# A change to a kernel

A Trainium2 kernel in raw Bass. Each change is traced through the code before it is run; then its result is given, and at the end why.

## The inputs

From the reference program:

~~~python
D_MODEL = 1024
BATCH = 1
SEQ = 512
DEPTH = 1
N_Q_HEADS = 8
N_KV_HEADS = 2
GROUP = N_Q_HEADS // N_KV_HEADS
HEAD_DIM = 64
ROT_DIM = HEAD_DIM // 4
ROPE_THETA = 500000.0
WINDOW = 128
ATTN_BLOCK = 128
ATTN_WIDTH = N_Q_HEADS * HEAD_DIM
KV_WIDTH = N_KV_HEADS * HEAD_DIM
HGRN_HEADS = 4
HGRN_KEY_DIM = 128
HGRN_VAL_DIM = 128
HGRN_KEY_WIDTH = HGRN_HEADS * HGRN_KEY_DIM
HGRN_WIDTH = HGRN_HEADS * HGRN_VAL_DIM
HGRN_CHUNK = 64
IN_SIZES = (ATTN_WIDTH, KV_WIDTH, KV_WIDTH,
            HGRN_KEY_WIDTH, HGRN_KEY_WIDTH, HGRN_WIDTH, HGRN_WIDTH,
            D_MODEL, D_MODEL)
IN_WIDTH = sum(IN_SIZES)
N_GROUPS = 4
EXPERTS_PER_GROUP = 8
N_EXPERTS = N_GROUPS * EXPERTS_PER_GROUP
TOP_K = 2
EXPERT_FF = 512
MOE_BLOCK = 128
NORM_EPS = 1e-6
CHUNK = 64
N_LEFT_CHUNKS = 8
BAND = (N_LEFT_CHUNKS + 1) * CHUNK
D_MIX = D_MODEL
D_ATTN = D_MIX // 2
N_HEADS = D_ATTN // HEAD_DIM
D_POOL = D_MIX - D_ATTN
POOL_WINDOWS = (2, 4, 8, 16)
N_POOL_GROUPS = len(POOL_WINDOWS)
def setup_inputs(seed=0):
    out = dict(first_inputs(seed))
    for name, value in second_inputs(seed + 1).items():
        if name != "x":
            out[name + "_2"] = value
    return out
def setup_inputs(seed=0):
    import zlib
    import numpy as np
    out = dict(_drawn_inputs(seed))
    spreads = {}
    factors = {'q_norm_w': 4.597,
     'k_norm_w': 7.335,
     'attn_sinks': 63.709,
     'hgrn_norm_w': 2.784,
     'b_router_group': 3.224,
     'q_norm_2': 7.971,
     'k_norm_2': 7.968}
    for name, (base, spread) in spreads.items():
        noise = np.random.default_rng([zlib.crc32(name.encode()), seed]).standard_normal(out[name].shape)
        drawn = base * np.exp(spread * noise) if base else spread * noise
        out[name] = __import__('jax').numpy.asarray(drawn.astype(out[name].dtype))
    for name, factor in factors.items():
        out[name] = (out[name] * factor).astype(out[name].dtype)
    return out
~~~

## The kernel

This version passes the check below. Parts that the changes do not touch are left out, as marked.

~~~python
from contextlib import ExitStack
import concourse.bass as bass
from concourse import mybir
ALU = mybir.AluOpType
ACT = mybir.ActivationFunctionType
AX = mybir.AxisListType
F32 = mybir.dt.float32
F32R = mybir.dt.float32r
I32 = mybir.dt.int32
U32 = mybir.dt.uint32
T, D, NB = 512, 1024, 4
EPS = 1e-6
# ... lines 13 to 30 left out
        self.sem, self.by, self.n, self.at, self.known = sem, by, 0, {}, False
# ... lines 32 to 35 left out
        self.at[key] = self.n
# ... lines 37 to 39 left out
class Port:
    def __init__(self, e):
        self.e, self.past = e, {}
    def wait_ge(self, sig, key):
        v = sig.value(key)
        if self.past.get(id(sig), 0) < v:
            self.past[id(sig)] = v
            self.e.wait_ge(sig.sem, v)
# ... lines 48 to 53 left out
class Banks:
    def __init__(self):
        self.held = [False] * 8
        self.at = 0
        self.lo, self.hi = 0, 8
    def span(self, lo, hi):
        self.lo, self.hi, self.at = lo, hi, lo
    def take(self, n=1):
        for _ in range(16):
            b = self.at
            if b % n == 0 and b + n <= self.hi and not any(self.held[b:b + n]):
                break
            self.at = self.at + 1 if self.at + 1 < self.hi else self.lo
        else:
            raise ValueError("no bank is free")
        self.at = b + n if b + n < self.hi else self.lo
        return self.hold(b, n)
# ... lines 71 to 75 left out
    def give(self, b, n=1):
        for i in range(n):
            self.held[b + i] = False
class Unit:
    def __init__(self, key, src, kc, n):
# ... lines 81 to 87 stand in the diff
        self.split = self.taken = 0
        self.spread, self.rounded = False, False
    def split_hi(self):
        self.steps.append(("hi", self.first + self.split))
        self.rounded = True
    def split_lo(self):
        self.steps.append(("lo", self.first + self.split))
        self.split += 1
        self.rounded = False
    def split_to(self, j):
        while self.split < min(j, len(self.units)):
            self.split_hi()
            self.split_lo()
# ... lines 101 to 105 left out
    def take(self, key):
        u = self.taken
        assert self.units[u].key == key, (self.units[u].key, key)
        self.split_to(u + (1 if self.spread else self.nh))
        self.taken += 1
        return self.first + u
# ... lines 112 to 133 left out
    for half in range(2):
# ... lines 135 to 142 left out
INP = [("qa", 0, 512), ("kv", 512, 768), ("qh", 768, 1280), ("gh", 2304, 2816), ("fh", 1280, 1792), ("ih", 1792, 2304),
       ("za0", 2816, 3328), ("za1", 3328, 3840), ("zb0", 3840, 4352), ("zb1", 4352, 4864)]
ZS = ("za0", "za1", "zb0", "zb1")
def make_plan(I):
# ... lines 147 to 158 left out
    p4 = []
# ... lines 160 to 174 left out
def dense_steps(S, feed, key, nu, nbk, order=None):
# ... lines 176 to 199 left out
def norm_steps(name, tb):
    return [("half", name, tb), ("normed", name, tb)]
# ... lines 202 to 204 left out
    for tb in order:
# ... lines 206 to 208 left out
def schedule_mixer1(S, p1):
    feed = Feed(S, p1, 0, 2)
    banks = Banks()
# ... lines 212 to 292 left out
        todo = [(h, lv) for h in range(4) for lv in range(8)]
# ... lines 294 to 317 left out
    main = [dense_steps(S, feed, (n,), 2, 4) for n, _, _ in INP[2:]] + [branch_a()]
# ... lines 319 to 330 left out
        at = S.index(("ev", ("wo", 0), i)) + 1
# ... lines 332 to 341 left out
        at = S.index(("ev", ("wo", 1), i)) + 1
        S[at:at] = follow[i]
def schedule_moe(S, loop):
    banks = Banks()
# ... lines 346 to 368 left out
        for tb in blocks:
# ... lines 370 to 409 left out
def with_opening(tail, opening):
# ... lines 411 to 413 left out
    hi, half, normed, lo = opening[:4]
# ... lines 415 to 423 left out
def first_gate_ffn(S, feed, pre, order):
    key = (pre, "g", 0, 0)
    a, b, c, d = order
    rest = [(0, c), (0, d), (1, c), (1, d)]
# ... lines 428 to 447 left out
    for half in range(2):
        for gi, (a, b) in enumerate(FCUTS):
# ... lines 450 to 472 left out
def schedule_mixer2(S, feed, p4, first4, next_feed):
    banks = Banks()
    out_feed = Feed(S, p4, first4, 4)
# ... lines 476 to 479 left out
    main = [dense_steps(S, feed, ("in2", c), 2, 4) for c in (1, 3, 2)]
    feed.spread = True
    def wo_steps(tb):
        for c in range(2):
            for half in range(2):
                if tb == 0:
                    S.extend({(0, 0): [("turn_rows", "ffn2", 3, 4)], (0, 1): norm_steps("ffn2", 1), (1, 0): [("turn_rows", "ffn2", 2, 6)],
                              (1, 1): [("half", "ffn2", 0)]}.get((c, half), []))
                    if c and half:
                        next_feed.split_to(1)
                S.append(("wo2", tb, c, half))
                yield 1
    def turn(w):
        for j in range(4):
            b = banks.take()
            S.append(("m2_T", w, j, b))
            banks.give(b)
    def turned(n):
        for kb in range(4 - n // 2):
            b = banks.take()
            S.append(("m2_turn", n, kb, b))
            banks.give(b)
    def values(n):
        b = banks.take()
        S.append(("m2_values", n, b))
        banks.give(b)
    def pooled(gi):
# ... lines 507 to 561 stand in the diff
def program(nc, I, out):
    ctx = ExitStack()
    base = (nc.sbuf_base + 127) // 128 * 128
    end = nc.sbuf_usable_end
    KB = 1024
    ring = base
    arena = base + 64 * KB
    def at(name, off, shape, dt=F32):
        n = 4
        for s in shape[1:]:
            n *= s
        o = arena + int(off * KB)
        assert o % 32 == 0 and o + n <= end, (name, off, n, end - arena)
        return nc.alloc_sbuf_tensor_at(name, shape, dt, offset=o)
    with ctx:
        sigs = []
        def sig(name, by=1):
            s = Sig(ctx.enter_context(nc.semaphore(name)), by)
            sigs.append(s)
            return s
        PS = ctx.enter_context(nc.psum_tensor("PS", [128, 8, 512], F32))
        raw = [nc.alloc_sbuf_tensor_at(f"raw{i}", [128, 2048], F32, offset=ring + i * 8 * KB) for i in range(4)]
        hi = [nc.alloc_sbuf_tensor_at(f"hi{i}", [128, 2048], F32R, offset=ring + (4 + i) * 8 * KB) for i in range(2)]
        lo = [nc.alloc_sbuf_tensor_at(f"lo{i}", [128, 2048], F32R, offset=ring + (6 + i) * 8 * KB) for i in range(2)]
# ... lines 586 to 594 left out
        SM = at("SM", 19.25, [128, 176])
        def cst(n):
            o, w = CW[n]
            return C1[:, o:o + w]
        def bc(a, axis, shape):
            return a.unsqueeze(axis).broadcast_to(shape)
# ... lines 601 to 691 left out
        xs_f2 = [at(f"xs{tb}_ffn2", o, [128, D]) for tb, o in enumerate((104, 88, 84, 80))]
        rows = {n: at(f"row_{n}", o, [128, D]) for n, o in (("ffn1", 92), ("n2", 28), ("ffn2", 108))}
        fxh, fxl = at("xh_ffn", 48, [128, 8, T], F32R), at("xl_ffn", 64, [128, 8, T], F32R)
        fth, ftl = at("th_ffn", 80, [128, 11, T], F32R), at("tl_ffn", 102, [128, 11, T], F32R)
        sg4 = [at(f"sg{i}_ffn", 124 + 2 * i, [128, 512]) for i in range(4)]
        xs2 = at("xs2", 32, [128, NB, D])
        xh2, xl2 = at("xh2", 48, [128, 8, T], F32R), at("xl2", 64, [128, 8, T], F32R)
        qn, kn, v2 = (at(n, 80 + 8 * i, [128, NB, 512]) for i, n in enumerate(("qn2", "kn2", "v2")))
        up = at("up", 104, [128, 4, 16 + T])
        q2T, k2T = at("q2T", 112.5, [128, 4, T]), at("k2T", 120.5, [128, 4, T])
        s2 = [at("s2a", 128.5, [128, 4, T]), at("s2b", 40, [128, 4, T])]
# ... lines 703 to 709 stand in the diff
        pTh, pTl = at("pTh", 48, [128, 4, T], F32R), at("pTl", 56, [128, 4, T], F32R)
        a2h, a2l = at("a2h", 64, [128, 4, T], F32R), at("a2l", 72, [128, 4, T], F32R)
        W0 = [at(f"PP{i}", 80 + 2.0625 * i, [128, 16 + T]) for i in range(2)]
        dd = [at(f"dd{i}", 84.25 + 2 * i, [128, T]) for i in range(4)]
        ot = at("ot", 32, [128, NB, D])
        d_first, d_const, d_late, d_out = (sig("d_" + n, 16) for n in ("first", "const", "late", "out"))
        d_x = [sig(f"d_x{i}", 16) for i in range(NB)]
        d_w = [sig(f"d_w{i}", 16) for i in range(12)]
        d_z = [sig(f"d_z{i}", 16) for i in range(2)]
        d_zr = [sig(f"d_zr{i}", 16) for i in range(8)]
# ... lines 720 to 726 stand in the diff
        p_rt, a_rt, v_rt, g_rt = sig("p_route"), sig("a_route"), sig("v_route"), sig("g_route")
        p_m2, a_m2, v_m2, g_m2 = sig("p_mix2"), sig("a_mix2"), sig("v_mix2"), sig("g_mix2")
        class Moe:
            def __init__(self, n, loop):
                self.loop = loop
                self.w = [sig(f"{n}d_w{i}", 16) for i in range(12)] if loop else d_w
                self.p, self.a, self.v = sig(n + "p_moe"), sig(n + "a_moe"), sig(n + "v_moe")
        p1, p2, p3, p4, p5 = make_plan(I)
        U = p1 + p2 + p3 + p4 + p5
        first_moe, first3 = len(p1), len(p1) + len(p2)
# ... lines 737 to 744 stand in the diff
                u = U[first + j]
                r, h = j % len(raws), j % len(his)
                u.raw, u.hi, u.lo = raws[r], his[h], los[h]
                u.raw_free = at_raw[r] if j < len(raws) else split_events(first + j - len(raws))
                u.hl_free = at_hl[h] if j < len(his) else [U[first + j - len(his)].done]
        for group, first, n in ((p1, 0, len(p1)), (p2, first_moe, len(p2)), (p3, first3, len(p3)), (p5, first5, len(p5))):
            for j in range(n):
                key = group[j].key
                ui = sum(1 for q in group[:j] if q.key == key)
                if group is not p2:
                    nbk = 4 if key[0][:3] != "ffn" or key[1] == "d" else (FCUTS[key[3]][1] - FCUTS[key[3]][0]) // 128
                    group[j].done = (p_mm, (key, ui, 0 if key[0] == "ffn2" and key[1] in "gu" and key[2:] == (0, 0) else nbk - 1))
# ... lines 757 to 764 stand in the diff
            return [f(max(u for u in range(first, first + n) if (u - first) % k == i)) for i in range(k)]
        place(0, len(p1), raw[0:3], hi, lo, [[]] * 3, [[]] * 2)
        r1, h1 = ends(0, len(p1), 3, split_events), ends(0, len(p1), 2, lambda u: [U[u].done])
        hg_done = [(v_hg, ("hTl", 3)), (a_at, ("o", 7))]
        z_done = [(d_z[0], 14), (d_z[1], 15)]
        moe_raw = [raw[3], rawx, rawy, *raw[0:3], *rawz, *rawg]
        moe_first = [hg_done + z_done, hg_done, hg_done + z_done + [(p_mm, (("ba", 1), 0, 3))], *r1, h1[0], h1[1], h1[0], h1[1],
                     U[len(p1) - 1].done, U[len(p1) - 1].done]
# ... lines 773 to 788 left out
        before, experts, experts_again, after = [], [], [], []
# ... lines 790 to 810 left out
        def x_ready(port, name, tb, c):
            if name == "n1":
                port.wait_ge(d_x[tb], 0)
            elif name == "ffn1":
                port.wait_ge(main.v, ("x", NP - 1, tb, c))
            elif name == "ffn2":
                port.wait_ge(v_m2, ("x", tb, c))
            else:
                port.wait_ge(v_ev, (("ffn1" if name == "n2" else "ffn2", "d", 1, c), tb))
# ... lines 820 to 824 left out
        def operand(key):
# ... lines 826 to 848 left out
            def ready(port, k, i):
                port.wait_ge(a_norm, ("n1", "h", k))
                port.wait_ge(v_norm, ("n1", "l", k))
# ... lines 852 to 859 left out
        def sp_program(sp):
            e = sp.e
            e.dma_start(C1[:, 0:128], I["c_f32"][:, 0:128]).then_inc(*d_first(0))
            e.dma_start(SM[:, 0:68], I["c_par"]).then_inc(*d_first(1))
            for tb in range(NB):
                e.dma_start(x_sb[:, tb, :], I["x"][0, tb * 128:tb * 128 + 128, :]).then_inc(*d_x[tb](0))
            def load(u, w):
                q = U[u]
                dst = q.raw[:, 0:q.kc * q.n].rearrange("p (k n) -> p k n", k=q.kc)
                e.dma_start(dst, q.src).then_inc(*w[q.slot](u))
            for u in range(3):
                load(u, d_w)
            e.dma_start(C1[:, 128:NC1], I["c_f32"][:, 128:NC1]).then_inc(*d_const(0))
            e.dma_start(M1[:, :], I["c_m1"]).then_inc(*d_const(1))
            e.dma_start(MK[:, :], I["c_mask"]).then_inc(*d_const(2))
            e.dma_start(POS[:, :], I["positions"]).then_inc(*d_const(3))
            e.dma_start(WQK[:, :, :].rearrange("p h d -> p (h d)"),
                        I["qk_norm"].partition_broadcast(128)[:, 0, :]).then_inc(*d_const(4))
            e.dma_start(HNW[:, :], I["hgrn_norm_w"].partition_broadcast(128)[:, 0, :]).then_inc(*d_const(5))
# ... lines 879 to 887 left out
            sp.wait_ge(v_ev, ("h", "ffn2", 1, 10))
            e.dma_start(FNB[:, :], I["final_norm_2"].partition_broadcast(128)[:, 0, :]).then_inc(*d_late(0))
# ... lines 890 to 897 left out
        def sp_again(sp):
            e = sp.e
            for j, q in enumerate(p2):
                u = first_moe + j
                if j >= 12:
# ... lines 903 to 920 stand in the diff
                if c == 0:
                    pool.wait_ge(p_mm, (("zb1",), 1, 3))
                else:
                    pool.wait_ge(v_hg, ("hTl", 3))
                    pool.wait_ge(a_ev, ("z", 0, 7))
# ... lines 926 to 929 left out
            def r_load():
                pool.wait_ge(v_hg, ("hTl", 3))
                e.dma_start(n2p[:, :], I["norm2_w"].rearrange("o (p k) -> p (o k)", k=8)).then_inc(*d_r(0))
                e.dma_start(WR[:, :, :], I["w_router"]).then_inc(*d_r(1))
                e.dma_start(BR[:, :], I["b_router"].partition_broadcast(128)[:, 0, :]).then_inc(*d_r(2))
            def hg_gate():
                pool.wait_ge(a_hg, ("gs", 3))
                pool.wait_ge(d_const, 5)
# ... lines 938 to 944 stand in the diff
            yield None, {}
            def row(name):
                e.dma_start(rows[name][:, :], I[{"ffn1": "ffn1_norm_2", "n2": "mix_norm_2", "ffn2": "ffn2_norm_2"}[name]].partition_broadcast(
                    128)[:, 0, :]).then_inc(*d_row[name](0))
            pool.wait_ge(main.p, ("cols", NP // GP - 1, 7))
# ... lines 950 to 958 stand in the diff
                pool.wait_ge(d_bt, 0)
                e.tensor_tensor(Bt[:, :, 128:256], Bt[:, :, 128:256], bc(cst("cmask"), 1, [128, 8, 128]),
# ... lines 961 to 1002 stand in the diff
        def pool_again(pool):
            pass
        def pe_moe(pe, m, freed, todo):
# ... lines 1006 to 1028 left out
            def loaded(kind, i, h):
                u = first_moe + 12 * i + {"g": 0, "u": 4, "d": 8}[kind] + 2 * h
                for q in range(2):
                    pe.wait_ge(m.w[U[u + q].slot], u + q)
# ... lines 1033 to 1077 left out
        def pe_program(pe):
# ... lines 1079 to 1104 left out
            def turn_hidden(n, i, b):
# ... lines 1106 to 1136 left out
            def ev(key, i):
# ... lines 1138 to 1209 left out
            def hg_sums(h, b):
                pe.wait_ge(a_ev, (("ih",), 3))
# ... lines 1212 to 1273 left out
            pe_moe(pe, main, freed, todo)
            todo.update({"turn_rows": turn_rows, "turn_hidden": turn_hidden})
# ... lines 1276 to 1279 left out
            pe_steps(before + experts)
            yield pe_steps, freed
            def m2_T(w, j, b):
# ... lines 1283 to 1289 stand in the diff
            def m2_scores(n):
                qb, j = 3 - n // 2, n % 2
                W = (qb + 1) * 128
                pe.wait_ge(a_m2, ("T", 1, 3))
                for hh in range(4):
                    taken(4 + hh)
                for hh in range(4):
                    h = 4 * j + hh
                    p0 = (h % 2) * 64
                    x = e.matmul(PS[:, 4 + hh, 0:W], q2T[p0:p0 + 64, h // 2, qb * 128:qb * 128 + 128],
                                 k2T[p0:p0 + 64, h // 2, 0:W], start=True, stop=True)
                    freed[4 + hh] = [(v_m2, ("far" if qb > 1 else "s", n))]
                x.then_inc(*p_m2(("sc", n)))
            def m2_turn(n, kb, b):
                taken(b)
                for hh in range(4):
                    pe.wait_ge(v_m2, ("w", n, hh))
                    x = e.transpose(PS[:, b, hh * 128:hh * 128 + 128], s2[n % 2][:, hh, kb * 128:kb * 128 + 128], ident)
                x.then_inc(*p_m2(("tr", n, kb)))
                freed[b] = [(a_m2, ("P", n, kb))]
            def m2_values(n, b):
                qb, j = 3 - n // 2, n % 2
                pe.wait_ge(a_m2, ("P", n, qb))
                pe.wait_ge(a_ev, (("in2", 2), 3))
# ... lines 1314 to 1316 left out
                    o = PS[(h % 2) * 64:(h % 2) * 64 + 64, b, (hh // 2) * 128:(hh // 2) * 128 + 128]
                    for kb in range(qb + 1):
                        x = e.matmul(o, v2[:, kb, h * 64:h * 64 + 64], P2[n % 2][kb][:, hh, :], start=kb == 0, stop=kb == qb)
# ... lines 1320 to 1327 stand in the diff
            def wo2(tb, c, half):
                if half == 0:
                    taken(c)
# ... lines 1331 to 1340 stand in the diff
                    w, t = slice(kk * 512, kk * 512 + 512), slice(tb * 128, tb * 128 + 128)
                    e.matmul(PS[:, c, :], xa[:, kk, t], h[:, w], start=half + kk == 0, stop=False)
                    e.matmul(PS[:, c, :], xa[:, kk, t], l[:, w], start=False, stop=False)
                    x = e.matmul(PS[:, c, :], xb[:, kk, t], h[:, w], start=False, stop=half == 1 and kk == 3)
                x.then_inc(*p_m2(("wo2", tb, c, half)))
                freed[c] = [(v_m2, ("x", tb, c))]
            todo = {"turn_rows": turn_rows, "turn_hidden": turn_hidden, "mm": mm, "ev": ev, "m2_T": m2_T, "m2_scores": m2_scores, "m2_turn": m2_turn,
                    "m2_values": m2_values, "m2_pooled": m2_pooled, "wo2": wo2}
# ... lines 1349 to 1357 left out
        def act_moe(act, m, todo):
            e = act.e
            def cols(g, c, b):
# ... lines 1361 to 1364 left out
                e.activation(XG[g % 2][:, c, :], PS[:, b, :], ACT.Copy, scale=n2p[:, c:c + 1]).then_inc(*m.a(("XG", g, c)))
# ... lines 1366 to 1370 left out
            def turn_h(i, b):
# ... lines 1372 to 1374 left out
                e.copy(HT[:, :, :].rearrange("p j f -> p (j f)"), PS[:, b, :]).then_inc(*m.a(("HT", i)))
            def down(i, b):
# ... lines 1377 to 1380 left out
                for h in range(2):
                    e.activation(YH[:, h, :], PS[:, b + h, :], ACT.Copy, scale=ws[:, i % 8:i % 8 + 1]).then_inc(*m.a(("YH", i, h)))
            todo.update({"cols": cols, "hidden": hidden, "turn_h": turn_h, "down": down})
        def act_program(act):
            e = act.e
            def rounded(u):
# ... lines 1387 to 1391 left out
                e.copy(q.hi[:, 0:w], q.raw[:, 0:w]).then_inc(*a_hi(u))
# ... lines 1393 to 1396 left out
            def normed(name, tb):
# ... lines 1398 to 1403 left out
            def turned(name, tb, b):
                th = NORMS[name][1]
                for h in range(2):
                    act.wait_ge(p_norm, (name, tb, h))
                    if name == "ffn2":
                        act.wait_ge(p_m2, ("wo2", 0, 1, 1))
                    e.copy(th[:, 4 * h:4 * h + 4, tb * 128:tb * 128 + 128],
                           PS[:, b + h, :].rearrange("p (k t) -> p k t", k=4)).then_inc(*a_norm((name, "h", tb, h)))
            def turn_hidden(n, i, b):
                act.wait_ge(p_norm, ("hT", n, i))
                e.copy(fth[:, 0:4, i * 128:i * 128 + 128],
                       PS[:, b, :].rearrange("p (k t) -> p k t", k=4)).then_inc(*a_ev(("hT", n, i)))
# ... lines 1416 to 1423 left out
            def turn(name):
                _, wcol, th, _, _ = NORMS[name]
                for c in range(8):
                    act.wait_ge(d_first, 1)
                    act.wait_ge(p_norm, (name, c))
                    e.activation(th[:, c, :], PS[:, c, :], ACT.Copy, scale=wcol[:, c:c + 1]).then_inc(*a_norm((name, "h", c)))
# ... lines 1430 to 1440 left out
            def ev(key, i):
# ... lines 1442 to 1529 left out
            def hg_gate():
# ... lines 1531 to 1533 left out
                for h in range(4):
                    act.wait_ge(a_ev, (("fh",), h))
# ... lines 1536 to 1540 left out
            def hg_scan(h):
                e.activation(E[h][:, :], bb[:, h, :], ACT.Copy, scale=-1.0, bias=1.0).then_inc(*a_hg(("k", h)))
# ... lines 1543 to 1546 left out
            def hg_tail1(h):
# ... lines 1548 to 1554 left out
                e.activation(TK[:, :], TK[:, :], ACT.Exp, scale=-1.0).then_inc(*a_hg(("TK", h)))
                e.activation(eb[:, :], bv[:, :, 127], ACT.Exp).then_inc(*a_hg(("eb", h)))
            def at_high():
                act.wait_ge(a_at, ("o", 7))
                act.wait_ge(p_at, ("val", 7))
                for c in range(4):
                    e.copy(aTh[:, c, :], attnT[:, c, :]).then_inc(*a_hg(("aT", c)))
            def hg_tail3(h, b):
# ... lines 1563 to 1565 left out
                e.copy(KN[:, :, :].rearrange("p c k -> p (c k)"), PS[:, b, 0:384]).then_inc(*a_hg(("KN", h)))
# ... lines 1567 to 1570 left out
            def hg_var(h):
# ... lines 1572 to 1575 left out
                e.activation(hs, hs, ACT.Exp, scale=-0.5).then_inc(*a_hg(("he", h)))
            def hg_turn(h, b):
                act.wait_ge(p_hg, ("hT", h))
                e.copy(hTh[:, h, :], PS[:, b, :]).then_inc(*a_hg(("hTh", h)))
# ... lines 1580 to 1587 left out
            def hn_turn(tb):
                act.wait_ge(p_rt, ("hnT", tb, 0))
                e.copy(hnT[:, 0:4, tb * 128:tb * 128 + 128], PS[:, 4 + 2 * (tb % 2), :].rearrange("p (c t) -> p c t", c=4)).then_inc(
                    *a_rt(("hnT", tb, 0)))
            def hn_high(tb):
                act.wait_ge(v_norm, ("hn", "rs", tb))
                e.activation(hnh[:, tb, :].rearrange("t (k p) -> t k p", k=8), x_sb[:, tb, :].rearrange("t (p k) -> t k p", k=8),
                             ACT.Copy, scale=rs4[:, tb:tb + 1]).then_inc(*a_rt(("hnh", tb)))
# ... lines 1596 to 1612 left out
            yield act_steps, {}
            def m2_norm(w):
                src, qs = (qn, kn)[w], QS2[:, 32 * w:32 * w + 32]
                for i in range(NB):
                    act.wait_ge(a_ev if w else v_ev, (("in2", w), i))
                    if w:
                        act.wait_ge(v_m2, ("ss", 0, i))
                    e.activation(s2[0][:, i, :], src[:, i, :], ACT.Square).then_inc(*a_m2(("sq", w, i)))
                act.wait_ge(v_m2, ("ms", w))
# ... lines 1622 to 1628 stand in the diff
                c = S4[:, 16 * (n % 2):16 * (n % 2) + 16]
                act.wait_ge(v_m2, ("nm", n))
                for q in range(4):
                    e.activation(s[:, q, :], s[:, q, :], ACT.Exp, bias=c[:, 4 + q:5 + q],
                                 accum_out=c[:, 8 + q:9 + q]).then_inc(*a_m2(("exp", n, q)))
            def m2_turn(n, kb, b):
                act.wait_ge(p_m2, ("tr", n, kb))
                if n >= 2:
                    act.wait_ge(p_m2, ("val", n - 2))
                e.copy(P2[n % 2][kb][:, :, :].rearrange("p h q -> p (h q)"), PS[:, b, :]).then_inc(*a_m2(("P", n, kb)))
            def m2_values(n, b):
                qb, j = 3 - n // 2, n % 2
                q = slice(qb * 128, qb * 128 + 128)
                act.wait_ge(p_m2, ("val", n))
                act.wait_ge(p_mm, (("in2", 2), 1, 3))
# ... lines 1644 to 1650 stand in the diff
            for name, *a in after:
                if name in todo:
                    todo[name](*a)
        def act_again(act):
# ... lines 1655 to 1659 left out
        def dve_moe(dve, m, todo):
# ... lines 1661 to 1668 left out
            def pick_block(g, tb):
                n = 2 * GP
                e.tensor_tensor(SE[g % 2][:, tb, :, :], bc(rkm[:, tb, n * g:n * g + n], 2, [128, n, WIN]),
                                bc(cst("iota"), 1, [128, n, WIN]), ALU.is_equal).then_inc(*m.v(("S", g, tb)))
            def weighted(i):
# ... lines 1674 to 1679 left out
                e.tensor_tensor(SW[i % 2][:, :, :].rearrange("p b (q s) -> p b q s", q=2), SE[i // GP % 2][:, :, q:q + 2, :].bitcast(F32),
                                bc(we[:, :, 2 * i:2 * i + 2], 3, [128, NB, 2, WIN]), ALU.mult).then_inc(*m.v(("SW", i)))
# ... lines 1682 to 1695 left out
            def down(i, b):
                dve.wait_ge(m.v, ("ws", i))
                for h in range(2):
                    dve.wait_ge(m.a, ("YH", i, h))
                    e.scalar_tensor_tensor(out=YL[:, h, :], in0=PS[:, b + h, :], scalar=ws[:, i % 8:i % 8 + 1],
                                           in1=YH[:, h, :].bitcast(F32), op0=ALU.mult, op1=ALU.subtract).then_inc(*m.v(("YL", i, h)))
# ... lines 1702 to 1708 left out
                         "added": added})
            return pick_block
        def dve_program(dve):
# ... lines 1712 to 1718 stand in the diff
                dve.wait_ge(a_norm, (name, "sqa", tb))
                e.tensor_scalar(msa[:, tb:tb + 1], ssa[:, tb:tb + 1], 1.0 / D, EPS, ALU.mult, ALU.add).then_inc(*v_norm((name, "msa", tb)))
            def normed(name, tb):
# ... lines 1722 to 1739 left out
            def turned(name, tb, b):
                _, th, tl, _ = NORMS[name]
                k, t = (slice(0, 4), slice(4, 8)), slice(tb * 128, tb * 128 + 128)
                for h in range(2):
                    dve.wait_ge(a_norm, (name, "h", tb, h))
                    e.tensor_tensor(tl[:, k[h], t], PS[:, b + h, :].rearrange("p (k t) -> p k t", k=4), th[:, k[h], t].bitcast(F32),
                                    ALU.subtract).then_inc(*v_norm((name, "l", tb, h)))
            def turn_hidden(n, i, b):
                t = slice(i * 128, i * 128 + 128)
                dve.wait_ge(a_ev, ("hT", n, i))
                e.tensor_tensor(ftl[:, 0:4, t], PS[:, b, :].rearrange("p (k t) -> p k t", k=4), fth[:, 0:4, t].bitcast(F32),
                                ALU.subtract).then_inc(*v_ev(("hT", n, i)))
# ... lines 1752 to 1759 left out
            def turn(name):
                _, wcol, th, tl, _ = NORMS[name]
                for c in range(8):
                    dve.wait_ge(a_norm, (name, "h", c))
                    e.scalar_tensor_tensor(out=tl[:, c, :], in0=PS[:, c, :], scalar=wcol[:, c:c + 1], in1=th[:, c, :].bitcast(F32),
                                           op0=ALU.mult, op1=ALU.subtract).then_inc(*v_norm((name, "l", c)))
# ... lines 1766 to 1791 left out
            def bounds():
                e.tensor_tensor(lm, l0, l1, ALU.max).then_inc(*v_at("lm"))
                dve.wait_ge(v_at, "lm")
                e.tensor_tensor(le0, l0, lm, ALU.subtract).then_inc(*v_at("le0"))
                e.tensor_tensor(le1, l1, lm, ALU.subtract).then_inc(*v_at("le1"))
# ... lines 1797 to 1805 left out
            def ev(key, i):
# ... lines 1807 to 1867 left out
                e.tensor_tensor(qkn[:, i, :, :], qkn[:, i, :, :], WQK[:, :, :], ALU.mult).then_inc(*v_at(("n2", i)))
# ... lines 1869 to 1919 left out
            def hg_gate():
# ... lines 1921 to 2037 left out
            def make_ones():
                dve.wait_ge(d_const, 5)
                e.tensor_copy(OU[:, 0:128], ones).then_inc(*v_rt(("ou", 0)))
                e.tensor_copy(OU[:, 128:256], cst("ustrict")).then_inc(*v_rt(("ou", 1)))
                dve.wait_ge(d_r, 2)
                dve.wait_ge(d_first, 1)
                e.tensor_tensor(WR[:, :, :], WR[:, :, :], bc(n2c, 2, [128, 8, 36]), ALU.mult).then_inc(*v_rt("wr"))
            def first_max(n, v, size, dec, m, eq, s):
# ... lines 2046 to 2048 left out
                e.tensor_tensor(eq, v, bc(m, 2, full), ALU.is_equal).then_inc(*v_rt((n, "eq")))
                dve.wait_ge(v_rt, (n, "eq"))
                e.tensor_tensor(eq, eq, bc(dec, 1, full), ALU.mult).then_inc(*v_rt((n, "order")))
# ... lines 2052 to 2054 left out
                e.tensor_tensor(eq, eq, bc(s, 2, full), ALU.is_equal).then_inc(*v_rt((n, "one")))
            def route():
# ... lines 2057 to 2060 left out
                e.tensor_tensor(ls, le, bc(g1h, 3, [128, 4, 4, 8]), ALU.mult).then_inc(*v_rt("ls"))
# ... lines 2062 to 2070 left out
                for k, o in enumerate((o1, o2)):
                    e.tensor_tensor(OO[k], bc(g1h, 3, [128, 4, 4, 8]), bc(o, 2, [128, 4, 4, 8]), ALU.mult).then_inc(*v_rt(("O", k)))
# ... lines 2073 to 2085 left out
                e.tensor_tensor(dlg, lg, bc(gm, 2, [128, 4, 4]), ALU.subtract).then_inc(*v_rt("dlg"))
# ... lines 2087 to 2090 left out
                e.tensor_tensor(e2, m2, m1, ALU.subtract).then_inc(*v_rt("e2"))
# ... lines 2092 to 2101 left out
                e.tensor_scalar(stp, cst("step8"), mxn, None, ALU.is_lt).then_inc(*v_rt("stp"))
# ... lines 2103 to 2106 left out
                for k in range(2):
                    e.tensor_tensor(Of[k], Of[k], bc(gwv[:, :, k], 2, [128, 4, 32]), ALU.mult).then_inc(*v_rt(("Ow", k)))
# ... lines 2109 to 2116 left out
            pick_block = dve_moe(dve, main, todo)
            todo.update({"lo": rest, "half": half, "normed": normed, "turned": turned})
# ... lines 2119 to 2121 left out
                        todo[name](*a)
            dve_steps(before + experts)
            yield dve_steps, {}
            def m2_norm(w):
# ... lines 2126 to 2132 stand in the diff
                e.tensor_scalar(qs, qs, 1.0 / 64, EPS, ALU.mult, ALU.add).then_inc(*v_m2(("ms", w)))
                dve.wait_ge(a_m2, ("sd", w))
                e.reciprocal(qs, qs).then_inc(*v_m2(("rq", w)))
                dve.wait_ge(v_m2, ("rq", w))
# ... lines 2137 to 2145 stand in the diff
                Wn = min(W, 256)
                Wf = W - Wn
                s = s2[n % 2][:, :, 0:W]
                c = S4[:, 16 * (n % 2):16 * (n % 2) + 16]
                dve.wait_ge(p_m2, ("sc", n))
                dve.wait_ge(g_m2, "bias")
                if n >= 2:
                    dve.wait_ge(p_m2, ("tr", n - 2, 4 - n // 2))
                e.scalar_tensor_tensor(out=s[:, :, Wf:W], in0=PS[:, 4:8, Wf:W], scalar=0.125, in1=Bt[:, 4 * j:4 * j + 4, 256 - Wn:256],
                                       op0=ALU.mult, op1=ALU.add).then_inc(*v_m2(("s", n)))
                done = "s"
                if Wf:
                    done = "far"
                    e.scalar_tensor_tensor(out=s[:, :, 0:Wf], in0=PS[:, 4:8, 0:Wf], scalar=0.125,
                                           in1=bc(bfar[:, 4 * j:4 * j + 4], 2, [128, 4, Wf]), op0=ALU.mult,
                                           op1=ALU.add).then_inc(*v_m2(("far", n)))
                dve.wait_ge(v_m2, (done, n))
                e.tensor_reduce(c[:, 0:4], s, AX.X, ALU.max).then_inc(*v_m2(("mx", n)))
                dve.wait_ge(v_m2, ("mx", n))
                e.tensor_scalar(c[:, 4:8], c[:, 0:4], -1.0, None, ALU.mult).then_inc(*v_m2(("nm", n)))
            def m2_weights(n):
# ... lines 2167 to 2169 left out
                dve.wait_ge(a_m2, ("exp", n, 3))
                e.reciprocal(c[:, 12:16], c[:, 8:12]).then_inc(*v_m2(("rl", n)))
                dve.wait_ge(v_m2, ("rl", n))
                for q in range(4):
                    e.tensor_tensor(s[:, q, :], s[:, q, :], c[:, 12 + q:13 + q].broadcast_to([128, W]),
                                    ALU.mult).then_inc(*v_m2(("w", n, q)))
            def m2_values(n, b):
                qb, j = 3 - n // 2, n % 2
                q = slice(qb * 128, qb * 128 + 128)
                dve.wait_ge(a_m2, ("ah", n))
                e.tensor_tensor(a2l[:, 2 * j:2 * j + 2, q], PS[:, b, 0:256].rearrange("p (c q) -> p c q", c=2),
                                a2h[:, 2 * j:2 * j + 2, q].bitcast(F32), ALU.subtract).then_inc(*v_m2(("al", n)))
            def m2_pooled(gi, b):
                dve.wait_ge(a_m2, ("pTh", gi))
                e.scalar_tensor_tensor(out=pTl[:, gi, :], in0=PS[:, b, :], scalar=psc[:, gi:gi + 1], in1=pTh[:, gi, :].bitcast(F32),
                                       op0=ALU.mult, op1=ALU.subtract).then_inc(*v_m2(("pTl", gi)))
            def wo2(tb, c, half):
                if half:
# ... lines 2188 to 2194 stand in the diff
                    todo[name](*a)
        def dve_again(dve):
            todo = {}
            dve_moe(dve, again, todo)
# ... lines 2199 to 2296 left out
def kernel(**inputs):
# ... lines 2298 to 2323 left out
    I = {n: nc.dram_tensor("in_" + n, a.shape, mybir.dt.from_np(a.dtype), kind="ExternalInput").ap()
# ... lines 2325 to 2329 left out
~~~

## The check

Each version is built for the chip and then run in the instruction-level simulator with its race detector on. The run must end, and the outputs must be finite and agree with the reference within bounds. A version can fail by a data race, a semaphore race, a deadlock, NaN or inf, wrong values, a read of memory that it has not written, or a refusal by the build. The simulator fills memory that was never written with NaN and refuses most reads of bytes that still belong to an earlier tile.

## Change 1, to the kernel above

~~~diff
--- before.py
+++ after.py
@@ -81,7 +81,6 @@
         self.key, self.src, self.kc, self.n = key, src, kc, n
         self.raw = self.hi = self.lo = self.slot = self.done = None
         self.raw_free, self.hl_free = [], []
-        self.cut = kc * n
 class Feed:
     def __init__(self, steps, units, first, ahead):
         self.steps, self.units, self.first, self.nh = steps, units, first, ahead
@@ -507,55 +506,85 @@
         b = banks.take()
         S.append(("m2_pooled", gi, b))
         banks.give(b)
+    def split_out(j):
+        S.append(("hi", first4 + j))
+        S.append(("lo", first4 + j))
     def side():
         S.append(("m2_norm", 0))
-        yield 6
+        yield 4
         turn(0)
-        yield 2
+        yield 4
         S.append(("m2_norm", 1))
-        yield 6
+        yield 3
         turn(1)
+        yield 1
         S.append(("m2_scores", 0))
         yield 2
-        S.append(("m2_pool",))
-        yield 2
+        S.append(("m2_scores", 1))
+        yield 1
         S.append(("m2_weights", 0))
-        S.append(("m2_scores", 1))
-        yield 2
+        yield 1
         turned(0)
+        yield 1
+        S.extend([("m2_scores", 2), ("m2_pool", 0), ("m2_pool", 1)])
+        yield 1
         S.append(("m2_weights", 1))
-        S.append(("m2_scores", 2))
-        yield 2
+        yield 1
         turned(1)
+        pooled(0)
+        pooled(1)
+        S.append(("m2_scores", 3))
+        yield 1
+        S.extend([("m2_pool", 2), ("m2_pool", 3), ("m2_row",), ("m2_weights", 2)])
+        yield 1
+        S.append(("m2_weights", 3))
+        yield 1
+        pooled(2)
+        pooled(3)
+        split_out(0)
+        yield 1
+        split_out(2)
         yield 100
         banks.span(2, 4)
-        pooled(0)
-        pooled(1)
-        S.append(("m2_weights", 2))
-        S.append(("m2_scores", 3))
         values(0)
         values(1)
-        pooled(2)
-        pooled(3)
-        out_feed.split_to(2)
+        split_out(1)
         turned(2)
-        out_feed.split_to(4)
+        split_out(3)
         main.append(wo_steps(3))
         yield 1
-        for n in range(4, 10):
-            if n == 8:
-                S.extend(norm_steps("ffn2", 3) + norm_steps("ffn2", 2))
-            if n - 1 < 8:
-                S.append(("m2_weights", n - 1))
-            if n < 8:
-                S.append(("m2_scores", n))
-            values(n - 2)
-            if n % 2:
-                main.append(wo_steps(3 - (n - 2) // 2))
-            yield 1
-            if n - 1 < 8:
-                turned(n - 1)
-            yield 1
+        turned(3)
+        S.append(("m2_scores", 4))
+        yield 1
+        values(2)
+        values(3)
+        S.append(("m2_scores", 5))
+        yield 1
+        S.append(("m2_weights", 4))
+        yield 1
+        main.append(wo_steps(2))
+        turned(4)
+        S.extend([("m2_weights", 5), ("m2_scores", 6)])
+        yield 1
+        turned(5)
+        values(4)
+        S.append(("m2_scores", 7))
+        yield 1
+        values(5)
+        S.append(("m2_weights", 6))
+        yield 1
+        turned(6)
+        S.append(("m2_weights", 7))
+        yield 1
+        main.append(wo_steps(1))
+        turned(7)
+        S.extend(norm_steps("ffn2", 3))
+        yield 1
+        values(6)
+        values(7)
+        S.extend(norm_steps("ffn2", 2))
+        yield 3
+        main.append(wo_steps(0))
     interleave(main, side())
     S.extend([("turned", "ffn2", 3, 4), ("normed", "ffn2", 0), ("turned", "ffn2", 2, 6)])
     next_feed.split_to(2)
@@ -703,7 +732,7 @@
         P2 = [[at(f"P2{i}{k}", o, [128, 4, 128]) for k, o in enumerate(os)]
               for i, os in enumerate(((136.5, 138.5, 140.5, 24), (26, 28, 30, 92.25)))]
         Bt = at("Bt", 32, [128, 8, 256])
-        QW = at("QW", 21, [128, 2, 64])
+        qkw = SM[:, 173:175]
         QS2 = at("QS2", 21.5, [128, 64])
         S4 = at("S4", 21.75, [128, 32])
         PW = at("PW", 22, [128, 4, 128])
@@ -720,7 +749,7 @@
         d_row = {n: sig("d_row_" + n, 16) for n in ("ffn1", "n2", "ffn2")}
         d_r, d_b, d_bt = sig("d_router", 16), sig("d_small", 16), sig("d_bias", 16)
         p_norm, a_norm, v_norm = sig("p_turned"), sig("a_norm"), sig("v_norm")
-        a_hi, v_lo, g_lo = sig("a_rounded"), sig("v_rest"), sig("g_rest")
+        a_hi, v_lo = sig("a_rounded"), sig("v_rest")
         p_mm, a_ev, v_ev = sig("p_product"), sig("a_evicted"), sig("v_evicted")
         p_at, a_at, v_at = sig("p_attn"), sig("a_attn"), sig("v_attn")
         p_hg, a_hg, v_hg, g_hg = sig("p_hgrn"), sig("a_hgrn"), sig("v_hgrn"), sig("g_hgrn")
@@ -737,8 +766,6 @@
         first4 = first3 + len(p3)
         first5 = first4 + len(p4)
         def split_events(u):
-            if U[u].cut < U[u].kc * U[u].n:
-                return [(a_hi, u), (v_lo, u), (g_lo, u)]
             return [(a_hi, u), (v_lo, u)]
         def place(first, n, raws, his, los, at_raw, at_hl):
             for j in range(n):
@@ -757,8 +784,6 @@
         main, again = Moe("", False), Moe("l_", True)
         for u in p2:
             u.done = (main.p, u.key)
-        for u in p4:
-            u.cut = 1024
         for j, u in enumerate(p4):
             u.done = (p_m2, ("wo2", 0, j // 2, j % 2))
         def ends(first, n, k, f):
@@ -903,18 +928,8 @@
                     sp.wait_ge(again.p, p2[earlier_unit(j)].key)
                 dst = q.raw[:, 0:q.kc * q.n].rearrange("p (k n) -> p k n", k=q.kc)
                 e.dma_start(dst, q.src).then_inc(*again.w[q.slot](u))
-        def pool_split(pool):
-            def rest(u):
-                q = U[u]
-                if q.cut == q.kc * q.n:
-                    return
-                c, w = q.cut, q.kc * q.n
-                pool.wait_ge(a_hi, u)
-                pool.e.tensor_tensor(q.lo[:, c:w], q.raw[:, c:w], q.hi[:, c:w].bitcast(F32), ALU.subtract).then_inc(*g_lo(u))
-            return rest
         def pool_program(pool):
             e = pool.e
-            rest = pool_split(pool)
             def z_load(c):
                 pool.wait_ge(d_z[0], 14)
                 pool.wait_ge(d_z[1], 15)
@@ -938,7 +953,7 @@
                 for h in range(4):
                     gv = gs[:, :, h * 128:h * 128 + 128]
                     e.tensor_tensor(gv, gv, bc(HNW[:, :], 1, [128, NB, 128]), ALU.mult).then_inc(*g_hg(("gs", h)))
-            todo = {"z_load": z_load, "r_load": r_load, "hg_gate": hg_gate, "lo": rest}
+            todo = {"z_load": z_load, "r_load": r_load, "hg_gate": hg_gate}
             for name, *a in before + experts:
                 if name in todo:
                     todo[name](*a)
@@ -950,9 +965,10 @@
             row("ffn1")
             pool.wait_ge(main.p, ("back", NP - 1, 3, 1))
             row("n2")
-            e.dma_start(QW[:, 0, :], I["q_norm_2"].partition_broadcast(128)[:, 0, :]).then_inc(*d_b(0))
-            e.dma_start(QW[:, 1, :], I["k_norm_2"].partition_broadcast(128)[:, 0, :]).then_inc(*d_b(1))
-            e.dma_start(PW[:, :, :], I["pool_w_2"][0].rearrange("g c d -> c g d")).then_inc(*d_b(2))
+            for w, name in enumerate(("q_norm_2", "k_norm_2")):
+                for h in range(2):
+                    e.dma_start(qkw[64 * h:64 * h + 64, w:w + 1], I[name].rearrange("o d -> d o")).then_inc(*d_b((w, h)))
+            e.dma_start(PW[:, :, :], I["pool_w_2"][0].rearrange("g c d -> c g d")).then_inc(*d_b("pool"))
             def m2_bias():
                 pool.wait_ge(v_norm, ("n2", "l", 3, 1))
                 e.dma_start(Bt[:, :, :], I["rel_tile"]).then_inc(*d_bt(0))
@@ -961,42 +977,10 @@
                                 ALU.add).then_inc(*g_m2("bias"))
                 pool.wait_ge(v_ev, (("ffn1", "d", 1, 1), 3))
                 e.memset(up[:, :, 0:16], 0.0).then_inc(*g_m2("up0"))
-            def m2_norm(w):
-                src = (qn, kn)[w]
-                for i in (1, 3):
-                    v = src[:, i, :].rearrange("p (h d) -> p h d", h=8)
-                    pool.wait_ge(v_m2, ("n1", w, i))
-                    pool.wait_ge(d_b, 2)
-                    e.tensor_tensor(v, v, bc(QW[:, w, :], 1, [128, 8, 64]), ALU.mult).then_inc(*g_m2(("n2", w, i)))
-            def m2_pool():
-                pool.wait_ge(a_m2, ("T", 1, 3))
-                for q, w in enumerate(W0):
-                    e.memset(w[:, 0:16], 0.0).then_inc(*g_m2(("w0", q)))
-                pool.wait_ge(a_ev, (("in2", 3), 3))
-                pool.wait_ge(g_m2, "up0")
-                pool.wait_ge(g_m2, ("w0", 1))
-                for gi in range(4):
-                    cur = up[:, gi, :]
-                    for k in range(gi + 1):
-                        d = 1 << k
-                        nx = W0[k % 2]
-                        if k:
-                            pool.wait_ge(g_m2, ("win", gi, k - 1))
-                        elif gi:
-                            pool.wait_ge(g_m2, ("dd", gi - 1))
-                        e.tensor_tensor(nx[:, 16:16 + T], cur[:, 16:16 + T], cur[:, 16 - d:16 - d + T],
-                                        ALU.add).then_inc(*g_m2(("win", gi, k)))
-                        cur = nx
-                    pool.wait_ge(g_m2, ("win", gi, gi))
-                    e.tensor_scalar(dd[gi][:, :], cur[:, 16:16 + T], 1.0 / (2 << gi), None, ALU.mult).then_inc(*g_m2(("mean", gi)))
-                    pool.wait_ge(g_m2, ("mean", gi))
-                    e.tensor_tensor(dd[gi][:, 0:16], cur[:, 16:32], cst("rc16")[:, gi * 16:gi * 16 + 16],
-                                    ALU.mult).then_inc(*g_m2(("edge", gi)))
-                    pool.wait_ge(g_m2, ("edge", gi))
-                    e.tensor_tensor(dd[gi][:, :], dd[gi][:, :], up[:, gi, 16:16 + T], ALU.subtract).then_inc(*g_m2(("dd", gi)))
-                pool.wait_ge(g_m2, ("dd", 3))
+            def m2_row():
+                pool.wait_ge(v_m2, ("dd", 3))
                 row("ffn2")
-            todo = {"m2_bias": m2_bias, "m2_norm": m2_norm, "m2_pool": m2_pool, "lo": rest}
+            todo = {"m2_bias": m2_bias, "m2_row": m2_row}
             for name, *a in after:
                 if name in todo:
                     todo[name](*a)
@@ -1283,7 +1267,7 @@
                 src = (qn, kn)[w]
                 taken(b)
                 for i in range(NB):
-                    pe.wait_ge(g_m2 if i % 2 else v_m2, ("n2", w, i))
+                    pe.wait_ge(v_m2, ("n1", w, i))
                     x = e.transpose(PS[:, b, i * 128:i * 128 + 128], src[:, i, j * 128:j * 128 + 128], ident)
                 x.then_inc(*p_m2(("T", w, j)))
                 freed[b] = [(a_m2, ("T", w, j))]
@@ -1320,8 +1304,8 @@
                 x.then_inc(*p_m2(("val", n)))
                 freed[b] = [(v_m2, ("al", n))]
             def m2_pooled(gi, b):
-                pe.wait_ge(g_m2, ("dd", gi))
-                pe.wait_ge(d_b, 2)
+                pe.wait_ge(v_m2, ("dd", gi))
+                pe.wait_ge(d_b, "pool")
                 taken(b)
                 e.matmul(PS[:, b, :], PW[:, gi, :], dd[gi][:, :], start=True, stop=True).then_inc(*p_m2(("pool", gi)))
                 freed[b] = [(v_m2, ("pTl", gi))]
@@ -1331,10 +1315,8 @@
                 u = first4 + 2 * c + half
                 for s, k in split_events(u):
                     pe.wait_ge(s, k)
-                if half:
-                    pe.wait_ge(v_m2, ("pTl", 3))
-                else:
-                    pe.wait_ge(v_m2, ("al", 2 * (3 - tb) + 1))
+                pe.wait_ge(v_m2, ("pTl", 3))
+                pe.wait_ge(v_m2, ("al", 2 * (3 - tb) + 1))
                 xa, xb = ((a2h, a2l), (pTh, pTl))[half]
                 h, l = U[u].hi, U[u].lo
                 for kk in range(4):
@@ -1622,7 +1604,8 @@
                 e.activation(qs, qs, ACT.Sqrt).then_inc(*a_m2(("sd", w)))
             def m2_T(w, j, b):
                 act.wait_ge(p_m2, ("T", w, j))
-                e.copy((q2T, k2T)[w][:, j, :], PS[:, b, :]).then_inc(*a_m2(("T", w, j)))
+                act.wait_ge(d_b, "pool")
+                e.activation((q2T, k2T)[w][:, j, :], PS[:, b, :], ACT.Copy, scale=qkw[:, w:w + 1]).then_inc(*a_m2(("T", w, j)))
             def m2_scores(n):
                 W = (4 - n // 2) * 128
                 s = s2[n % 2][:, :, 0:W]
@@ -1644,7 +1627,6 @@
                 e.copy(a2h[:, 2 * j:2 * j + 2, q], PS[:, b, 0:256].rearrange("p (c q) -> p c q", c=2)).then_inc(*a_m2(("ah", n)))
             def m2_pooled(gi, b):
                 act.wait_ge(p_m2, ("pool", gi))
-                act.wait_ge(p_mm, (("in2", 2), 1, 3))
                 e.activation(pTh[:, gi, :], PS[:, b, :], ACT.Copy, scale=psc[:, gi:gi + 1]).then_inc(*a_m2(("pTh", gi)))
             todo = {"half": half, "normed": normed, "turned": turned, "turn_hidden": turn_hidden, "ev": ev, "m2_norm": m2_norm, "m2_T": m2_T, "m2_scores": m2_scores,
                     "m2_turn": m2_turn, "m2_values": m2_values, "m2_pooled": m2_pooled, "hi": todo["hi"]}
@@ -1712,7 +1694,7 @@
             e = dve.e
             def rest(u):
                 q = U[u]
-                c = q.cut
+                c = q.kc * q.n
                 dve.wait_ge(a_hi, u)
                 e.tensor_tensor(q.lo[:, 0:c], q.raw[:, 0:c], q.hi[:, 0:c].bitcast(F32), ALU.subtract).then_inc(*v_lo(u))
             def half(name, tb):
@@ -2126,7 +2108,6 @@
                 src, qs = (qn, kn)[w], QS2[:, 32 * w:32 * w + 32]
                 for i in range(NB):
                     dve.wait_ge(a_m2, ("sq", w, i))
-                    dve.wait_ge(d_b, 2)
                     e.tensor_reduce(qs[:, 8 * i:8 * i + 8], s2[0][:, i, :].rearrange("p (h d) -> p h d", h=8), AX.X,
                                     ALU.add).then_inc(*v_m2(("ss", w, i)))
                 dve.wait_ge(v_m2, ("ss", w, 3))
@@ -2137,9 +2118,33 @@
                 for i in range(NB):
                     v = src[:, i, :].rearrange("p (h d) -> p h d", h=8)
                     e.tensor_tensor(v, v, bc(qs[:, 8 * i:8 * i + 8], 2, [128, 8, 64]), ALU.mult).then_inc(*v_m2(("n1", w, i)))
-                    if i % 2 == 0:
-                        dve.wait_ge(v_m2, ("n1", w, i))
-                        e.tensor_tensor(v, v, bc(QW[:, w, :], 1, [128, 8, 64]), ALU.mult).then_inc(*v_m2(("n2", w, i)))
+            def m2_pool(gi):
+                if gi == 0:
+                    dve.wait_ge(p_m2, ("T", 0, 3))
+                    for q, w in enumerate(W0):
+                        e.memset(w[:, 0:16], 0.0).then_inc(*v_m2(("w0", q)))
+                    dve.wait_ge(v_m2, ("w0", 1))
+                    dve.wait_ge(g_m2, "up0")
+                    dve.wait_ge(p_m2, ("T", 1, 3))
+                dve.wait_ge(a_ev, (("in2", 3), gi))
+                cur = up[:, gi, :]
+                for k in range(gi + 1):
+                    d = 1 << k
+                    nx = W0[k % 2]
+                    if k:
+                        dve.wait_ge(v_m2, ("win", gi, k - 1))
+                    elif gi:
+                        dve.wait_ge(v_m2, ("dd", gi - 1))
+                    e.tensor_tensor(nx[:, 16:16 + T], cur[:, 16:16 + T], cur[:, 16 - d:16 - d + T],
+                                    ALU.add).then_inc(*v_m2(("win", gi, k)))
+                    cur = nx
+                dve.wait_ge(v_m2, ("win", gi, gi))
+                e.tensor_tensor(dd[gi][:, 0:16], cur[:, 16:32], cst("rc16")[:, gi * 16:gi * 16 + 16],
+                                ALU.mult).then_inc(*v_m2(("edge", gi)))
+                e.scalar_tensor_tensor(out=dd[gi][:, 16:T], in0=cur[:, 32:16 + T], scalar=1.0 / (2 << gi), in1=up[:, gi, 32:16 + T],
+                                       op0=ALU.mult, op1=ALU.subtract).then_inc(*v_m2(("mean", gi)))
+                dve.wait_ge(v_m2, ("edge", gi))
+                e.tensor_tensor(dd[gi][:, 0:16], dd[gi][:, 0:16], up[:, gi, 16:32], ALU.subtract).then_inc(*v_m2(("dd", gi)))
             def m2_scores(n):
                 qb, j = 3 - n // 2, n % 2
                 W = (qb + 1) * 128
@@ -2188,7 +2193,7 @@
                     v = x_sb[:, tb, c * 512:c * 512 + 512]
                     dve.wait_ge(p_m2, ("wo2", tb, c, 1))
                     e.tensor_tensor(v, v, PS[:, c, :], ALU.add).then_inc(*v_m2(("x", tb, c)))
-            todo = {"half": half, "normed": normed, "turned": turned, "turn_hidden": turn_hidden, "ev": ev, "m2_norm": m2_norm, "m2_scores": m2_scores, "m2_weights": m2_weights,
+            todo = {"half": half, "normed": normed, "turned": turned, "turn_hidden": turn_hidden, "ev": ev, "m2_norm": m2_norm, "m2_pool": m2_pool, "m2_scores": m2_scores, "m2_weights": m2_weights,
                     "m2_values": m2_values, "m2_pooled": m2_pooled, "wo2": wo2, "lo": todo["lo"]}
             for name, *a in after:
                 if name in todo:
~~~

### Trace

1. Hunks in order.
 - `cut`, `pool_split` and `g_lo` go. The lo half is written wholly by DVE with `c = q.kc * q.n`.
 - `side()` is re-timed. `m2_pool` becomes four per-group DVE steps, `pooled(0..3)` move before `yield 100`, and `split_out`, `m2_row` and a new values/weights order appear.
 - `QW` is replaced by `qkw = SM[:, 173:175]`. `d_b` has five increments: (0,0), (0,1), (1,0), (1,1), "pool".
 - GpSimd loses `m2_norm` and `m2_pool`.
 - PE waits for `("n1", w, i)`, `("dd", gi)` on `v_m2`, and in `wo2` for both `("pTl", 3)` and the `al` value.
 - ACT `m2_T` scales by `qkw`. ACT `m2_pooled` loses `act.wait_ge(p_mm, (("in2", 2), 1, 3))`.
 - DVE gains `m2_pool(gi)` and loses the QW multiply.

2. Cut removal. For a p4 unit w = 2048, DVE now writes `q.lo[:, 0:2048]` after `a_hi`. `split_events` gives `(a_hi, u), (v_lo, u)`, and PE in `wo2` waits for each. Every byte has a writer and a waiter.

3. Norm weights. Previously q and k rows were multiplied along the free dim by QW. After the transpose a partition holds d of head 2j or 2j+1. The DMAs put 64 values at partitions 0-63 and the same 64 at 64-127, so the scale is the same product. ACT waits for `(d_b, "pool")`, the fifth increment, 80. All five DMAs share `d_b`, and 80 needs every one in full. `[128,1]` as an ACT scale is legal. Columns 173 and 174 lie within the 176 of SM; whether another name uses them is in left-out lines.

4. Is PE too early on `("n1", w, i)`? That increment sits on the only remaining multiply that writes `src[:, i, :]`. PE then reads it and nothing else writes it. The GpSimd waits on `d_b` went with their reads of QW. Closed.

5. `m2_pool` on DVE. gi = 0: memsets at W0[0] (80 KB) and W0[1] (82.0625 KB) wait for `("T", 0, 3)`, so the qn reads (80-88) are done. `("T", 1, 3)` precedes the window writes and dd[2], dd[3] (up to 92.25, in kn 88-96). The window for k = 0 reads `up` from 15 to 16+T; the pad was cleared under `up0`, and the body comes from `a_ev (("in2", 3), gi)`. gi = 2: k = 0 writes W0[0], k = 1 waits "win" 0 and writes W0[1], k = 2 waits "win" 1 and writes W0[0]. gi = 3 ends in W0[1].
 The edge write covers dd 0:16 and the "mean" write covers 16:512: disjoint and complete. `("edge", gi)` is waited for before the in-place subtract. Does a waiter on `("dd", gi)` also cover "mean"? DVE is a strict FIFO queue and "mean" is incremented before "dd" in the same count, so the larger value includes it. Next gi waits "dd" before reusing W0[0]. The arithmetic is the same mean minus `up`. Good.

6. `row("ffn2")` writes 108-112 KB, inside `up` (104-112.25). `m2_row` waits for `v_m2 ("dd", 3)`, after the last DVE read of `up`. That closes it.

7. Attention reuse. n = 2 scores write s2[0] after `("tr", 0, 3)`, and `turned(0)` stands before them in S. `scores(3)` follows `turned(1)`, `scores(4)` follows `turned(2)`, `scores(5)` follows `turned(3)`, 6 and 7 follow 4 and 5. P2: turn n waits `("val", n-2)`, and values(0), (1) precede turned(2), (3); values(2), (3) precede turned(4), (5); values(4), (5) precede turned(6), (7). Each awaited step stands earlier, so no slot cycle appears. `scores(1)` before `weights(0)` uses other S4 columns (16:32) and s2b, which is independent.

8. `m2_pooled` now. Its ACT write is pTh at 48-56 KB (4 × 512 × 4 = 8 KB) and its DVE write is pTl at 56-64 KB. The buffer there is `xh2` at 48, `[128, 8, T]`, 16 KB: 48-64. k = 0..3 lie in 48-56 and k = 4..7 in 56-64. The in2 products take their normed input from these bytes; the removed wait on the last in2-2 product, before the first write over them, fits that. Is something else now ordering the write after those reads?

9. Where does `pooled(0)` fall? `main` is three chains with nu = 2, nbk = 4, that is 8 products each and 24 together, order 1, 3, 2. New yields before `pooled(0)`: 4+4+3+1 = 12, +2 = 14, +1 (scores 1) = 15, +1 (weights 0) = 16, +1 (turned 0) = 17, +1 (scores 2 and pool 0, 1) = 18, +1 (weights 1) = 19. So pooled(0), pooled(1) enter after about 19 main steps and pooled(2), pooled(3) after about 22. With a step per product, chain in2-2 fills steps 17 to 24, and `yield 100` drains the rest. `dense_steps` and `interleave` bodies are left out, so one step per product is an inference. It agrees with `m2_pool 0` placed at 18, just after in2-3 ends at 16, with the bank span narrowed only after the drain, and with `wo_steps` yielding once per product.

10. Follow group 0. PE: matmul into bank b, increments `("pool", 0)`, then goes on to the later in2-2 products. ACT: waits `p_m2 ("pool", 0)` only, writes 48-50 KB. DVE: waits `a_m2 ("pTh", 0)` only, writes 56-58 KB, which is k = 4 of `xh2`. If the order is unit-outer, unit 1 (k = 4..7, assuming kc = 4) is still running: pTh's half is already finished with, but pTl's is not. If it is block-outer, both halves are still read. Either way pTl meets a PE read.

11. Could ACT or DVE have passed another wait covering it? ACT evictions of in2-2 reached by then wait only for their own i, not i = 3. `("dd", gi)` depends on in2-3. TensorE completes matmuls in order, so `("pool", 0)` covers only products issued before it, never later ones. `m2_values` keeps its wait on `(("in2", 2), 1, 3)`, but on ACT it stands after all four pooled steps. Nothing closes this.

12. `wo2` waits for `("pTl", 3)` and the `al` value at both halves, before its reads; step order 3, 2, 1, 0 finds values(1), (3), (5), (7) already in S. No fault.

13. Weighing. The forecast is a data race: ACT/DVE writing pTh/pTl over `xh2` while PE still has in2-2 products to read from it, with the sole ordering wait removed and the step moved ahead of the drain. Overwritten operands could also give wrong values, but the race detector should report first. The main doubt is the unseen step granularity: were main already drained by step 19, PE order through `("pool", gi)` would close it.

Verdict before the run: it fails with a data race (chance of passing: 17 in 100).

### Result

The version read memory that it had not written, or went out of bounds.

~~~text
RuntimeError: Attempt to read data for sbuf tensor xh2_190 (id: 147) accessed memory that's potentially conflicting with
  - pTh_212 (line 604, 
~~~

## Trying a fix

Steps 8 to 11 found this fault. The message, cut after its pTh entry, names `xh2_190` as the tensor read and `pTh_212` as the conflicting one: `m2_pooled` writes 48-56 KB, half of `xh2`'s 48-64 KB, before the remaining `("in2", 2)` products read it.

~~~diff
--- before.py
+++ after.py
@@ -532,6 +532,4 @@
         yield 1
         turned(1)
-        pooled(0)
-        pooled(1)
         S.append(("m2_scores", 3))
         yield 1
@@ -540,6 +538,4 @@
         S.append(("m2_weights", 3))
         yield 1
-        pooled(2)
-        pooled(3)
         split_out(0)
         yield 1
@@ -547,4 +543,8 @@
         yield 100
         banks.span(2, 4)
+        pooled(0)
+        pooled(1)
+        pooled(2)
+        pooled(3)
         values(0)
         values(1)
@@ -1628,4 +1628,5 @@
             def m2_pooled(gi, b):
                 act.wait_ge(p_m2, ("pool", gi))
+                act.wait_ge(p_mm, (("in2", 2), 1, 3))
                 e.activation(pTh[:, gi, :], PS[:, b, :], ACT.Copy, scale=psc[:, gi:gi + 1]).then_inc(*a_m2(("pTh", gi)))
             todo = {"half": half, "normed": normed, "turned": turned, "turn_hidden": turn_hidden, "ev": ev, "m2_norm": m2_norm, "m2_T": m2_T, "m2_scores": m2_scores,
~~~

All products stand before the pooled steps, and ACT waits for the last one; DVE follows through `pTh`. The wait alone would deadlock: PE's `pooled(2)` needs a `dd` that DVE computes after its `pooled(0)`, ahead of that product. Banks 2 and 3 rotate, each freed by an earlier `pTl`. A second fault may remain in `split_out(0)` or `split_out(2)`, whose buffer waits are left out, or in `SM` columns 173 and 174. The balance favours a pass. Chance of passing: 76 in 100.

The patched version passed the check.

The run confirms that the patched version is ordered and ends; it was not run on a chip. The patch cures the fault but gives up the pooled steps' place among the in2 products. With the steps behind the drain, TensorE's order alone may cover the reads; neither hunk ran alone. "All products stand before the pooled steps" and "would deadlock" both rest on the bodies of `interleave` and `dense_steps`, which are left out. "each freed by an earlier `pTl`" is false for `pooled(0)` and `pooled(1)`, which wait for older users of banks 2 and 3.

## Why change 1 failed

The deciding rule comes from the check as stated: the simulator refuses most reads of bytes that another tensor's write has since taken. Before the change two things protected these bytes: ACT's wait for the last in2-2 product, and the place of all four pooled steps behind `yield 100`.

A chip would be harmed too: before the in2-2 products that are left, PE's `m2_scores(3)` waits through `taken` for `("pTl", 0)` and `("pTl", 1)`, so such a product could multiply `pTh` values as normed input. Not run.

The trace in hindsight. The trace reached the cause; step 13 went wrong in choosing the label. It assumed "the race detector should report first", with no line or page behind it. The check as stated says, apart from its mention of a data race, that the simulator refuses most reads of bytes that still belong to an earlier tile, and steps 8 to 11 had found a read of `xh2` after a write through another name on the same bytes.

Step 10 is also false where it says that, unit-outer, "pTh's half is already finished with". By step 9's own count `pooled(0)` falls after 19 steps, while the first unit of in2-2 would fill steps 17 to 20. Step 20 would still read k = 0..3, the half under `pTh`. The step granularity itself remains an inference.

Step 9 places `m2_pool 0` "at 18"; it is appended after 17 units of yield, before the 18th. The trace named no second, separate fault; its `pTl` write is the same one. In the patched version the bytes still overlap, but that write is ordered too.

To carry over. When a change moves the writer of an aliased SBUF tensor earlier or drops its wait on the old tensor's last read, count which reads still follow it in the step list. If one of them reads those bytes and no other wait orders it before the write, the version is at fault, and this simulator may report that as a refused read or as a race.
